# A change to a kernel

A Trainium2 kernel in raw Bass. Each change is traced through the code before it is run; then its result is given, and at the end why.

## The inputs

From the reference program:

~~~python
D_MODEL = 1024
BATCH = 1
SEQ = 512
DEPTH = 1
DEC_BATCH = 1
DEC_SEQ = 1024
PAST_LEN = 128
GRID_W = 64
N_Q_HEADS = 16
N_KV_HEADS = 4
HEAD_DIM = 64
Q_BLOCK = 128
ROPE_THETA = 10000.0
AXIS_DIM = HEAD_DIM // 2
Q_WIDTH = N_Q_HEADS * HEAD_DIM
KV_WIDTH = N_KV_HEADS * HEAD_DIM
SSM_WIDTH = 512
SSM_GROUP = 16
N_SSM_GROUPS = SSM_WIDTH // SSM_GROUP
SSM_STATE = 64
N_DIRECTIONS = 2
STEP_MIN = 1e-3
STEP_MAX = 1e-1
D_FF = 4 * D_MODEL
EPS = 1e-6
IN_WIDTH = Q_WIDTH + 2 * KV_WIDTH + SSM_WIDTH + 2 * D_MODEL
SPLIT_POINTS = (
    Q_WIDTH,
    Q_WIDTH + KV_WIDTH,
    Q_WIDTH + 2 * KV_WIDTH,
    Q_WIDTH + 2 * KV_WIDTH + SSM_WIDTH,
    Q_WIDTH + 2 * KV_WIDTH + SSM_WIDTH + D_MODEL,
)
kernel_name = "hybrid_gated_s5_axial_gqa_encoder"
_drawn_inputs = setup_inputs
def setup_inputs(seed: int = 0) -> dict:
    key = jax.random.key(seed)
    ks = jax.random.split(key, 24)
    f32 = jnp.float32
    def normal(k, shape, scale):
        return jax.random.normal(k, shape, f32) * scale
    n_idx = jnp.arange(SSM_STATE, dtype=f32)
    lam_shape = (DEPTH, N_DIRECTIONS, N_SSM_GROUPS, SSM_STATE)
    return {
        "x_prompt": jax.random.normal(ks[0], (BATCH, SEQ, D_MODEL), f32),
        "x_sample": jax.random.normal(ks[1], (DEC_BATCH, DEC_SEQ, D_MODEL), f32),
        "norm_mix": 1.0 + normal(ks[2], (DEPTH, D_MODEL), 0.02),
        "w_in": normal(ks[3], (DEPTH, D_MODEL, IN_WIDTH), D_MODEL ** -0.5),
        "q_norm": 1.0 + normal(ks[4], (DEPTH, HEAD_DIM), 0.02),
        "k_norm": 1.0 + normal(ks[5], (DEPTH, HEAD_DIM), 0.02),
        "w_attn_proj": normal(ks[6], (DEPTH, Q_WIDTH, D_MODEL), Q_WIDTH ** -0.5),
        "ssm_lambda_re": -0.5 + normal(ks[7], lam_shape, 0.01),
        "ssm_lambda_im": math.pi * n_idx + normal(ks[8], lam_shape, 0.01),
        "ssm_log_step": jax.random.uniform(ks[9], (DEPTH, N_DIRECTIONS, N_SSM_GROUPS), f32,
                                           math.log(STEP_MIN), math.log(STEP_MAX)),
        "ssm_b_re": normal(ks[10], (DEPTH, N_DIRECTIONS, N_SSM_GROUPS, SSM_STATE, SSM_GROUP), SSM_GROUP ** -0.5),
        "ssm_b_im": normal(ks[11], (DEPTH, N_DIRECTIONS, N_SSM_GROUPS, SSM_STATE, SSM_GROUP), SSM_GROUP ** -0.5),
        "ssm_c_re": normal(ks[12], (DEPTH, N_DIRECTIONS, N_SSM_GROUPS, SSM_GROUP, SSM_STATE), SSM_STATE ** -0.5),
        "ssm_c_im": normal(ks[13], (DEPTH, N_DIRECTIONS, N_SSM_GROUPS, SSM_GROUP, SSM_STATE), SSM_STATE ** -0.5),
        "ssm_d": normal(ks[14], (DEPTH, SSM_WIDTH), 1.0),
        "w_glu_a": normal(ks[15], (DEPTH, SSM_WIDTH, D_MODEL), SSM_WIDTH ** -0.5),
        "w_glu_b": normal(ks[16], (DEPTH, SSM_WIDTH, D_MODEL), SSM_WIDTH ** -0.5),
        "w_out": normal(ks[17], (DEPTH, D_MODEL, D_MODEL), D_MODEL ** -0.5),
        "norm_mlp": 1.0 + normal(ks[18], (DEPTH, D_MODEL), 0.02),
        "w_ff1": normal(ks[19], (DEPTH, D_MODEL, D_FF), D_MODEL ** -0.5),
        "w_ff2": normal(ks[20], (DEPTH, D_FF, D_MODEL), D_FF ** -0.5),
    }
def setup_inputs(seed=0):
    import zlib
    import numpy as np
    out = dict(_drawn_inputs(seed))
    spreads = {}
    factors = {'norm_mix': 8.0, 'q_norm': 8.0, 'k_norm': 8.0, 'ssm_lambda_re': 8.0, 'norm_mlp': 3.251}
    for name, (base, spread) in spreads.items():
        noise = np.random.default_rng([zlib.crc32(name.encode()), seed]).standard_normal(out[name].shape)
        drawn = base * np.exp(spread * noise) if base else spread * noise
        out[name] = __import__('jax').numpy.asarray(drawn.astype(out[name].dtype))
    for name, factor in factors.items():
        out[name] = (out[name] * factor).astype(out[name].dtype)
    return out
~~~

## The kernel

This version passes the check below. Parts that the changes do not touch are left out, as marked.

~~~python
import math
from dataclasses import dataclass
from contextlib import ExitStack
import numpy as np
import concourse.bass as bass
from concourse import mybir
ALU = mybir.AluOpType
ACT = mybir.ActivationFunctionType
AX = mybir.AxisListType
F32 = mybir.dt.float32
F32R = mybir.dt.float32r
F16 = mybir.dt.float16
BF16 = mybir.dt.bfloat16
P = 128
D_MODEL = 1024
D_FF = 4096
HEAD = 64
NQ, NKV = 16, 4
LEN_A, LEN_B = 512, 1024
TOK = LEN_A + LEN_B
BLK = 512
NBLK = TOK // BLK
# ... lines 23 to 26 left out
CHUNK = 8
GROUPS, GC, STATE = 32, 16, 64
# ... lines 29 to 43 left out
BATCH = 4
# ... lines 45 to 54 left out
KH = KD // 2
class Stores:
    def __init__(self, nc, ctx):
# ... lines 58 to 62 left out
        self.attention = [sem(f"stored_attention{s}") for s in range(2)]
# ... lines 64 to 81 left out
class Middle:
    def __init__(self, nc, ctx, st):
        sb = lambda name, shape, dt=F32: ctx.enter_context(nc.sbuf_tensor(name, shape, dt))
        sem = lambda name: ctx.enter_context(nc.semaphore(name))
        half = KD * BLK
        block = self.block = [sb(f"block{c}", [P, 2 * half], F32R) for c in range(NBLK)]
        self.x_hi, self.x_lo = ([b[:, i * half:(i + 1) * half].rearrange("p (k n) -> p k n", k=KD) for b in block]
                                for i in range(2))
        keys = NKV * TOK
        halfwords = [b[:].bitcast(F16) for b in block]
        self.k1, self.k2 = (halfwords[i][:, 0:keys].rearrange("p (h n) -> p h n", h=NKV) for i in range(2))
        place = lambda kv, i: halfwords[kv // 2][:, keys + (2 * (kv % 2) + i) * BLK:keys + (2 * (kv % 2) + i + 1) * BLK]
        self.q1, self.q2 = ([place(kv, i) for kv in range(NKV)] for i in range(2))
        first, second = f32(block[0])[:, half:half + 2 * LEN_A], f32(block[2])
        self.v_raw = [[t_of[:, t * n:(t + 1) * n] for t in range(2)] for t_of, n in ((first, LEN_A), (second, LEN_B))]
        self.nmax = [st.stage[1][:, 16 * s:16 * s + BLK // P // 2].bitcast(F16) for s in range(NKV)]
# ... lines 98 to 102 left out
        self.k_first_in = [sem(f"a_k_first_in{s}") for s in range(2)]
        self.k_head_in = sem("a_k_head_in")
        self.k_in = [sem(f"a_k_in{s}") for s in range(2)]
        self.v_in = sem("a_v_in")
        self.v_turned = sem("a_v_turned")
        self.q_in = [sem(f"a_q_in{s}") for s in range(NKV)]
        self.nmax_in = [sem(f"a_nmax_in{s}") for s in range(NKV)]
        self.ones_set = sem("a_ones_set")
        self.max_mm = sem("a_max_mm")
        self.max_found = sem("a_max_found")
# ... lines 113 to 125 stand in the diff
    def turn_v(self, pe, bank, i):
        c, t = divmod(i, 2)
        raw = self.v_raw[0 if c == 0 else 1][t]
        for j in range(4):
            kt = j if c == 0 else 4 * (c - 1) + j
            mm = pe.transpose(bank[:, j * P:(j + 1) * P], raw[:, kt * P:(kt + 1) * P], self.ident[:])
# ... lines 132 to 141 stand in the diff
                     self.nmax[s][:]).then_inc(self.nmax_in[s], 16)
    def max_query(self, kv, j):
        return self.q1[kv].rearrange("d (p j) -> d j p", p=P)[:, j]
class Ahead:
    N_MIX = 6
    def __init__(self, nc, ctx, mid):
        sb = lambda name, shape, dt=F32: ctx.enter_context(nc.sbuf_tensor(name, shape, dt))
        sem = lambda name: ctx.enter_context(nc.semaphore(name))
        with nc.sbuf_tensor("a_v", [P, TOK // P, NKV, V_ROW + HEAD], F16) as self.v:
# ... lines 151 to 156 left out
        self.y_hi, self.y_lo = (sb(f"t_y_{n}", [P, 4, BLK], F32R) for n in ("hi", "lo"))
        self.block = mid.block
        halves = lambda b: [b[:, i * KD * BLK:(i + 1) * KD * BLK].rearrange("p (k n) -> p k n", k=KD) for i in range(2)]
        self.a_hi, self.a_lo = halves(mid.block[0]), halves(mid.block[1])
        self.h_hi, self.h_lo = halves(mid.block[2])
# ... lines 162 to 187 left out
    def load_first(self, sp, mix, c):
        t0, _, lo = self.chunk(c)
        sp.dma_start(f32(lo), mix[t0:t0 + 2, :, 0:BLK].rearrange("k p n -> p k n")).then_inc(self.first_in, 16)
    def high(self, act, c, k):
        _, hi, lo = self.chunk(c)
        act.wait_ge(self.first_in, 16 * self.N_MIX)
        half = act.activation(hi[:, k], f32(lo[:, k]), ACT.Copy)
        if k == 1:
            half.then_inc(self.mixhi_ready, 1)
    def low(self, dve, c, k):
        _, hi, lo = self.chunk(c)
        dve.wait_ge(self.mixhi_ready, c + 1)
        half = dve.tensor_tensor(lo[:, k], f32(lo[:, k]), f32(hi[:, k]), ALU.subtract)
        if k == 1:
            half.then_inc(self.mixlo_ready, 1)
def store_outputs(sp, mix_y, y, b_groups, done, chunk_toks=range(CHUNK)):
    for t in chunk_toks:
        for pos, k0, n in ((0, 0, CH_A), (LEN_A, CH_A, CH_B)):
            sp.dma_start(mix_y[:, b_groups, pos + t * n:pos + (t + 1) * n],
                         y[t * GC:(t + 1) * GC, :, k0:k0 + n]).then_inc(done, 16)
# ... lines 208 to 256 left out
def project(nc, block, st, sh, twice, x_t, w_in, gain, ones_d, qk_gain, head_mean_d, tables_d, lam_d, step_d, b_d, c_d, d_d,
            sign_d, ident_d, proj, roped):
    with ExitStack() as ctx:
# ... lines 260 to 270 left out
        r_words = [sb(f"p1_{n}", [P, 2, BLK]) for n in ("r_hi", "r_lo")]
        r_hi, r_lo = (t[:].rearrange("p s n -> p (s n)")[:, 0:BLK].bitcast(F16).rearrange("p (s n) -> p s n", s=2)
# ... lines 273 to 301 left out
        X_PARTS = ((0, 1, 3, 5, KD), (0, 2, 4, 6, KD), (0, 2, 4, 6, KD))
# ... lines 303 to 316 left out
        stored = st.u_v
# ... lines 318 to 330 left out
        hi_out = [sem(f"p1_hi_out{s}") for s in range(2)]
        lo_out = [sem(f"p1_lo_out{s}") for s in range(2)]
# ... lines 333 to 345 left out
        cols = lambda b: slice(b * BLK, (b + 1) * BLK)
# ... lines 347 to 373 left out
        def _(sp):
            def load_w(m, s):
                sp.dma_start(w_raw[s][:], w_in[m]).then_inc(w_in_s[s], 16)
            def load_x(b, j):
                k0, k1 = X_PARTS[b][j:j + 2]
                sp.dma_start(slots[b][:, k0:k1], x_t[b][:, k0:k1]).then_inc(x_in[b][j], 16)
# ... lines 380 to 405 left out
            wait_read(0, KD)
            sp.dma_start(sh.cc, c_d).then_inc(cc_in, 16)
# ... lines 408 to 415 stand in the diff
                        s = r // NBLK
                        sp.wait_ge(wlo_ready, 2 * i + (s + 3))
                        load_w(2 * i + (s + 4), s)
                    k = r - ROPE_LAG
                    if has(i, k, behind, own):
                        sp.wait_ge(qn_ready, 6 * i + (k + 1))
                        for p in range(2):
# ... lines 423 to 433 stand in the diff
                    sp.wait_ge(evicted, 6 * i + (6 + 3 * s + 3))
                    if i == QK_PAIRS:
                        sp.wait_ge(polar_ready, 5 + s)
                    sp.dma_start(proj[2 * i + s], stage[s][:]).then_inc(stored[s], 16)
            all_pairs(sp, pair)
            for s in range(2):
                sp.wait_ge(hi_out[s], 16 * (NQK // 2))
                sp.wait_ge(lo_out[s], 16 * (NQK // 2))
# ... lines 442 to 445 left out
        def _(act):
# ... lines 447 to 491 left out
            def pair(i, behind, own):
# ... lines 493 to 503 left out
                for r in range(6):
                    k = r - SUM_LAG
                    if has(i, k, behind, own):
                        act.wait_ge(sum_ready, 6 * i + (k + 1))
                        if not first or k >= 2:
                            act.wait_ge(hi_out[k % 2], 48 * i + 16 * (k // 2))
                        act.activation(r_hi[:, k % 2], qn[:, k % 2], ACT.Copy).then_inc(hi_ready, 1)
# ... lines 511 to 541 left out
        def _(pool):
# ... lines 543 to 557 left out
            both = lambda t: (t[:, 0], t[:, 1])
# ... lines 559 to 616 left out
        def _(dve):
# ... lines 618 to 680 left out
            def low_half(i, k):
                n = 6 * i
                dve.wait_ge(hi_ready, n + (k + 1))
                if not (is_first(i) and k < 2):
                    dve.wait_ge(lo_out[k % 2], 48 * i + 16 * (k // 2))
                dve.tensor_tensor(r_lo[:, k % 2], qn[:, k % 2], r_hi[:, k % 2],
                                  ALU.subtract).then_inc(lo_ready, 1)
            def cosine(i, k, kind):
                n, s, tok = 6 * i, k % 2, cols(k % 3)
# ... lines 690 to 697 left out
                dve.tensor_tensor(u, qn[:, s], table[:, 0, tok], ALU.mult).then_inc(cos_ready, 1)
            def sine_sum(i, k):
                n, s, tok = 6 * i, k % 2, cols(k % 3)
                dve.wait_ge(sw_in[s], 96 * i + (32 * (k // 2) + 32))
                dve.tensor_tensor(sw[:, s], sw[:, s], table[:, 1, tok], ALU.mult).then_inc(sin_ready, 1)
                dve.wait_ge(cos_ready, n + (k + 1))
                dve.wait_ge(sin_ready, n + (k + 1))
                dve.tensor_tensor(qn[:, s], stage[k % 6 // 3][:, tok], sw[:, s], ALU.add).then_inc(sum_ready, 1)
# ... lines 706 to 719 left out
            def pair(i, behind, own, kinds=(0, 0), rows=range(6)):
                first = is_first(i)
                for r in rows:
                    s, b = divmod(r, NBLK)
                    dve.wait_ge(summed, 6 * i + (r + 1))
                    if b == 0 and not own and not (isinstance(i, int) and i == QK_PAIRS):
                        dve.wait_ge(stored[s], 16 * i - 16 * QK_PAIRS)
# ... lines 727 to 843 left out
def gates_and_states(nc, block, st, sh, mid, ps, w_in, proj, mix, roped, lag_d, bw_d, done):
    with ExitStack() as ctx:
# ... lines 846 to 902 left out
        stored = st.gates
# ... lines 904 to 907 left out
        cols = lambda c: slice(c * BLK, (c + 1) * BLK)
# ... lines 909 to 925 left out
        def _(sp):
# ... lines 927 to 945 left out
            def load_rows(b):
                after = b.next()
                sp.wait_ge(in_ready, b.times(1, 1))
                for l in range(CHUNK):
                    rows = slice(l * GC, (l + 1) * GC)
                    sp.dma_start(lag_rows[rows], lag_d[l, :, group_slice(after)].rearrange(
                        "x g n -> x (g n)").unsqueeze(0).broadcast_to([GC, 2, W])).then_inc(rows_in.sem, 16)
# ... lines 953 to 958 left out
            for c in range(NBLK):
                sp.sem_inc(stored[c], 16)
            for c in range(NBLK):
# ... lines 962 to 966 left out
                sp.dma_start(proj[GA_T - 1][:, cols(c)], st.stage[1][:, cols(c)]).then_inc(st.u_v[1], 16)
            sp.wait_ge(st.u_v[1], N_UV + 16 * (NBLK - 1))
            def batch(b, first, last):
                def store_gate(r):
                    sp.wait_ge(evicted, b.times(GB, r + 3))
                    sp.dma_start(proj[b.times(2, GA_T + r // NBLK)][:, cols(r % NBLK)],
                                 gate[:, r % 2]).then_inc(stored[r % NBLK], 16)
# ... lines 974 to 988 left out
                if first:
                    load_w(1)
                    rows_out.wait(sp, 16 * (CHUNK + 2 * GROUPS // CHUNK))
# ... lines 992 to 1017 left out
        def _(act):
# ... lines 1019 to 1027 left out
            for s in range(2):
                act.wait_ge(done.hi_out[s], done.n_out)
                act.wait_ge(done.lo_out[s], done.n_out)
# ... lines 1031 to 1044 left out
            def batch(b, first, last):
                def evict(r):
                    act.wait_ge(summed, b.times(GB, r + 1))
                    act.wait_ge(stored[(r - 2) % NBLK], b.times(32, 16 * ((r + 1) // NBLK) + 16))
# ... lines 1049 to 1075 left out
            act.wait_ge(mid.ones_set, NKV)
# ... lines 1077 to 1083 left out
        def _(pool):
# ... lines 1085 to 1122 left out
            for s in range(2):
                pool.wait_ge(done.hi_out[s], done.n_out)
                pool.wait_ge(done.lo_out[s], done.n_out)
# ... lines 1126 to 1135 left out
            for kv in range(NKV):
                pool.wait_ge(summed, BATCHES * GB - 2 + kv // 2)
                pool.memset(mid.q2[kv][HEAD:P], 0.0).then_inc(mid.ones_set, 1)
            pool.memset(mid.k2[HEAD:P, :, 0:LEN_A], 1.0).then_inc(mid.ones_set, 1)
            pool.wait_ge(evicted, BATCHES * GB + 3)
            pool.wait_ge(mid.ones_set, NKV + 1)
        @block.vector
        def _(dve):
# ... lines 1144 to 1234 left out
            for s in range(2):
                dve.wait_ge(done.hi_out[s], done.n_out)
                dve.wait_ge(done.lo_out[s], done.n_out)
# ... lines 1238 to 1241 left out
            before = n_link[0]
# ... lines 1243 to 1255 left out
            for u_ in range(2):
                for j in range(4):
                    dve.wait_ge(mid.max_mm, 4 * u_ + j + 1)
# ... lines 1259 to 1262 left out
        def _(pe):
# ... lines 1264 to 1290 left out
            def batch(b, first, last):
# ... lines 1292 to 1310 left out
                for j in range(BATCH):
                    for x in range(2):
                        rows = in_w[:, x, j] if first else in_rows[x][:, j]
                        mm = pe.matmul(ps[:, S_BANK + j, x * NCH:(x + 1) * NCH], rows, u[b.par][:, j],
# ... lines 1315 to 1328 left out
                    mm.then_inc(t_done, 1)
                for r in (2, 3, 4):
# ... lines 1331 to 1341 stand in the diff
                    elif u_:
                        pe.wait_ge(mid.max_found, 2 + j - 1)
                    pe.matmul(ps[:, first_bank(u_, j)], mid.max_query(u_, j), mid.k1[:, u_, 0:LEN_A],
# ... lines 1345 to 1351 stand in the diff
            pe.wait_ge(mid.max_found, 2 + 4)
            for i in range(2):
# ... lines 1354 to 1356 left out
def attention(nc, block, st, mid, fore, ps, proj, roped, mix_y, mix, mix_t, w_tail):
    with ExitStack() as ctx:
        sb = lambda name, shape, dt=F32: ctx.enter_context(nc.sbuf_tensor(name, shape, dt))
        sem = lambda name: ctx.enter_context(nc.semaphore(name))
        k1, k2, q1, q2, nmax = mid.k1, mid.k2, mid.q1, mid.q2, mid.nmax
        v = fore.v
        v1, v2 = v[:, :, :, 0:HEAD], v[:, :, :, V_ROW:]
        p32 = [sb(f"a_p32{s}", [P, BLK]) for s in range(QKP)]
        p_hi = [t[:].bitcast(BF16).rearrange("p (n half) -> p n half", half=2)[:, :, 1] for t in p32]
        p_lo = [sb(f"a_plo{s}", [P, BLK], F16) for s in range(QKP)]
# ... lines 1367 to 1369 left out
        k_first_in, k_in, ones_set = mid.k_first_in, mid.k_in, mid.ones_set
        v_turned = mid.v_turned
        q_in, nmax_in, max_mm, max_found = mid.q_in, mid.nmax_in, mid.max_mm, mid.max_found
        stored = st.attention
# ... lines 1374 to 1414 left out
        def v_part(table, sq, it, kv, kt):
            return table.get((kv, kt)) if sq is A and isinstance(it, int) and it == 0 else None
        def v_place(t, i):
            c, half = divmod(i, 2)
            return t[:, 4 * c:4 * c + 4, 2 * half:2 * half + 2]
# ... lines 1420 to 1424 left out
        def average(dve, u, s, t):
            bank = ps[:, O_BANK + s, 0:BLK // P * V_ROW].rearrange("p (j c) -> p j c", c=V_ROW)
            dve.reciprocal(inverse[:, s], bank[:, :, HEAD]).then_inc(summed_up, 1)
            dve.wait_ge(summed_up, u + 3)
            dve.tensor_tensor(by_query[t][:, :, s * HEAD:(s + 1) * HEAD], bank[:, :, 0:HEAD],
                              inverse[:, s].unsqueeze(2).broadcast_to([P, BLK // P, HEAD]),
# ... lines 1431 to 1440 left out
            return B if sq is A else None
        @block.sync
# ... lines 1443 to 1457 stand in the diff
                elif g == 2:
# ... lines 1459 to 1473 stand in the diff
                    blk = sq.blk0 + bi
                    def iteration(g, first_g, last_g):
                        it = g + 4 * bi
                        last = last_g and bi == n_blk - 1
                        for kv in range(NKV):
# ... lines 1479 to 1482 left out
                            if not last_g:
                                mid.load_q(sp, roped, kv, g + (4 * kv + 1), blk)
                            elif blk + 1 < NBLK:
                                mid.load_q(sp, roped, kv, 4 * kv, blk + 1)
                            before = pairs_before(sq, it, kv) - 1
                            if kv == 2:
                                store(before, 0, g, blk)
                            elif kv == 0 and not first_g:
                                store(before, 1, g + (2 * NKV - 1), blk)
                            elif kv == 0 and blk:
                                store(before, 1, 3 * NKV - 1, blk - 1)
# ... lines 1494 to 1500 stand in the diff
                        iteration(2, False, False)
                    else:
# ... lines 1503 to 1508 left out
        def _(pool):
            pool.memset(v[:, :, :, HEAD:V_ROW], 1.0).then_inc(ones_set, 1)
            pool.wait_ge(ones_set, NKV + 2)
            pool.memset(k2[HEAD:P, :, LEN_A:TOK], 1.0).then_inc(ones_set, 1)
            pool.wait_ge(ones_set, NKV + 3)
# ... lines 1514 to 1525 left out
            for n in range(4):
                four_steps(FIRST_B + 6 + n)
                part = slice(2 * n, 2 * n + 2)
# ... lines 1529 to 1536 left out
        def _(act):
# ... lines 1538 to 1542 left out
            act.wait_ge(summed_up, 1)
            for c in range(NBLK):
                act.wait_ge(st.gates[c], 16 * (2 * KD) + 16)
# ... lines 1546 to 1552 stand in the diff
                    for kv in range(NKV):
                        for kt in range(sq.n):
                            step = it * (4 * sq.n) + (sq.s0 + kv * sq.n + kt)
# ... lines 1556 to 1563 left out
                            if sq is B and isinstance(it, int) and it == 0 and (kv, kt) in W_HIGH:
                                n = W_HIGH[kv, kt]
                                part = slice(4 * n, 4 * n + 4)
# ... lines 1567 to 1641 left out
        def output(pe, sq, unit, pair, s, kt, step, quad):
# ... lines 1643 to 1648 left out
            rows = [slice(j * P, (j + 1) * P) for j in range(BLK // P)]
            out = [ps[:, O_BANK + s % 2, j * V_ROW:j * V_ROW + HEAD + 1] for j in range(BLK // P)]
            for j in range(BLK // P):
                pe.matmul(out[j], p_hi[kt % QKP][:, rows[j]], v[:, tile, s, 0:HEAD + 1], start=first and j == 0,
                          stop=False, skip_group_check=True)
                pe.matmul(out[j][:, 0:HEAD], p_hi[kt % QKP][:, rows[j]], v2[:, tile, s], start=False,
                          stop=False, skip_group_check=True)
            wait_plo(pe, quad, kt % QKP, False)
            for j in range(BLK // P):
                mm = pe.matmul(out[j], p_lo[kt % QKP][:, rows[j]], v[:, tile, s, 0:HEAD + 1], start=False,
# ... lines 1659 to 1661 left out
        def _(pe):
            pe.sem_inc(pv_done, QKP)
            pe.sem_inc(turned, 2)
            def max_part(sq, u, s, kt):
                per = sq.n // 4
                j, half = divmod(kt, per)
                if half == 0:
                    pe.wait_ge(max_found, 4 * u + (j - 1 if sq is A else j + 1))
                bank = MX_BANK + (j if sq is A else 2 * (j % 2) + half)
                key0 = (sq.kt0 + 4 * half) * P
                mm = pe.matmul(ps[:, bank], mid.max_query(s, j),
                               k1[:, s, key0:key0 + BLK], start=True, stop=True)
                if half == per - 1:
                    mm.then_inc(max_mm, 1)
            for n, sq in enumerate(SEQS):
                pe.wait_ge(k_in[n], (16, 32 + 16 * NKV)[n])
                pe.wait_ge(ones_set, (NKV + 1, NKV + 3)[n])
                def iteration(it, last):
                    for kv in range(NKV):
                        unit = it * 4 + (sq.u0 + kv)
# ... lines 1682 to 1693 stand in the diff
                            pe.wait_ge(exp_done, step + 1)
                            if sq is A and isinstance(it, int) and it == 0 and kv == 0 and kt < 2:
                                pe.wait_ge(max_found, 2 + 4 + 3 + kt)
# ... lines 1697 to 1702 stand in the diff
                                if kv == 0 and kt == LAG:
                                    pe.wait_ge(v2_ready, 1)
                                    pe.wait_ge(ones_set, NKV + 2)
                                if kv == 1 and kt == LAG:
                                    pe.wait_ge(v2_ready, 2)
                                if kv >= 2 and kt < 2:
                                    pe.wait_ge(v2_ready, 2 * kv - 1 + kt)
# ... lines 1710 to 1715 stand in the diff
                            if i is not None:
                                pe.wait_ge(k_in[1], 32)
# ... lines 1718 to 1725 left out
                            elif isinstance(it, int) and it == 0 and kv == 0:
# ... lines 1727 to 1751 left out
LATER = [(0, 0), (0, 1), (1, 0), (1, 1), (2, 0), (2, 1), (3, 0), (3, 1), (3, 2), (4, 0), (4, 1), (4, 2), (4, 3), (5, 0),
# ... lines 1753 to 1806 left out
def tail(nc, block, st, fore, twice, ps, mix, proj, x1_d, normed_d, quart_d, x_t, w_tail, gain, ones_d, y_t,
         mid, last_unit):
    with ExitStack() as ctx, ExitStack() as merge_ctx:
# ... lines 1810 to 1838 left out
        place = [{(c, kt, i): early[12 * kt + 2 * c + i] for c in range(6) for kt in range(KH) for i in range(2)}, {}]
# ... lines 1840 to 1865 left out
        halves = lambda t: [t[0][:, 0:KH], t[0][:, KH:KD], t[1][:, 0:KH], t[1][:, KH:KD]]
# ... lines 1867 to 1870 left out
        LAST_BANK, LAST_PAIR, t_last = 3, NBLK * NQ // 2 - 1, 1
# ... lines 1872 to 1979 left out
        sb_of = lambda it: it.half * 2 * FF_GROUPS + it.n
# ... lines 1981 to 1983 left out
        for i, it in enumerate(f2_items):
            for j in range(2):
                bank, cell = f2_bank(sb_of(it), it.d, j), (it.half, *cell_of(it, j))
# ... lines 1987 to 1989 left out
        def _(sp):
# ... lines 1991 to 2001 left out
                sp.dma_start(g_raw[s][:], gates[s][:, :, 0:BLK]).then_inc(g_in[s], 16)
            next_w(0, 1, 1)
# ... lines 2004 to 2013 stand in the diff
                    sp.wait_ge(sg_ready, b * KD + 1)
                else:
                    sp.wait_ge(mixlo_ready, b * N_MIX + c - 1)
                if c < N_MIX:
                    t0 = chunk(c)[0]
                    sp.dma_start(g_raw[s][:], mix[t0:t0 + 2, :, blk_of(b)].rearrange(
# ... lines 2020 to 2026 left out
            def load_unit(r):
# ... lines 2028 to 2031 left out
                elif r > 3:
# ... lines 2033 to 2068 left out
            def load_later(i):
# ... lines 2070 to 2078 left out
                sp.dma_start(f32(place[1][d, kt, 1]), quart_d[kt, QUARTERS.index(d)]).then_inc(later_in[i % 4].sem, 16)
# ... lines 2080 to 2082 left out
            for b in range(NBLK):
                for m in range(KD):
# ... lines 2085 to 2090 left out
                    elif m == 0:
                        store_x1(b - 1, KD // 2 - 1)
                    elif m >= 4:
# ... lines 2094 to 2105 left out
                        hn_out.wait(sp, 16 * 4 * LAST)
                        load_stage(0)
# ... lines 2108 to 2114 stand in the diff
                        next_w(b, S_2 + m + 1, (m + 1) % 2)
                    elif b < LAST:
# ... lines 2117 to 2120 left out
                    elif m == 0:
# ... lines 2122 to 2125 left out
                    elif m in (1, 3):
                        stage_free(m // 2)
                        load_stage(m // 2 + 2)
                    elif m >= KD - 2:
# ... lines 2130 to 2173 left out
        def _(pool):
# ... lines 2175 to 2180 left out
            for t in range(END):
                if t in feed.first_lows:
                    kt = t - feed.first_lows[0]
                    hi, lo = (place[0][T4, kt, k] for k in range(2))
                    mixed_hi.wait(pool, 6 * KH + kt + 1)
                    pool.tensor_tensor(lo, part(kt, T4), f32(hi), ALU.subtract).then_inc(lo_pool.sem, 1)
                if t in feed.late_lows:
                    i = feed.late_lows[t]
                    hi, lo = (place[1][*LATER[i], k] for k in range(2))
                    mixed_hi.wait(pool, 28 + i + 1)
                    pool.tensor_tensor(lo, f32(lo), f32(hi), ALU.subtract).then_inc(lo_pool.sem, 1)
# ... lines 2192 to 2195 left out
        def _(act):
# ... lines 2197 to 2206 left out
            def f_high(t):
# ... lines 2208 to 2214 left out
                elif d == A22:
# ... lines 2216 to 2219 left out
            def mix_high(kt, c):
# ... lines 2221 to 2224 left out
                act.activation(place[0][c, kt, 0], part(kt, c), ACT.Copy).then_inc(mixed_hi.sem, 1)
            def later_high(i):
                hi, lo = (place[1][*LATER[i], k] for k in range(2))
                later_in[i % 4].wait(act, 16 * (i // 4 + 1))
                act.activation(hi, f32(lo), ACT.Copy).then_inc(mixed_hi.sem, 1)
# ... lines 2230 to 2234 left out
            for b in range(NBLK):
                if b == 0:
                    act.preload_act_table(ACT.Sigmoid)
                for m in range(KD):
# ... lines 2239 to 2245 stand in the diff
                        w_high(b, 2 * m + 2, 0)
                    if b and m == 0:
# ... lines 2248 to 2347 left out
        def _(dve):
# ... lines 2349 to 2354 left out
            def mix_low(b, c, src):
                _, hi, lo = chunk(c)
                dve.wait_ge(mixhi_ready, b * N_MIX + c + 1)
                dve.tensor_tensor(lo, src, f32(hi), ALU.subtract).then_inc(mixlo_ready, 1)
# ... lines 2359 to 2402 left out
            def later_low(i):
                hi, lo = (place[1][*LATER[i], k] for k in range(2))
                mixed_hi.wait(dve, 28 + i + 1)
                dve.tensor_tensor(lo, f32(lo), f32(hi), ALU.subtract).then_inc(mixed_lo.sem, 1)
# ... lines 2407 to 2433 left out
            def evict(t, j):
                it, i = feed.items[t], feed.f2_before[t]
                m, c = cell_of(it, j)
                if it.n < 2 and it.d == 0 and j == 0:
                    x1f_in[it.n].wait(dve, 32 * (it.half + 1))
# ... lines 2439 to 2572 left out
        def _(pe):
# ... lines 2574 to 2614 left out
            for t in range(END):
# ... lines 2616 to 2618 left out
                if it.kind == "f1":
# ... lines 2620 to 2643 left out
                    for k in range(KH):
                        out, last = ps[:, bank, 0:QN], k == KH - 1
                        x_hi, x_lo = place[it.half][d, k, 0], place[it.half][d, k, 1]
# ... lines 2647 to 2653 left out
                else:
                    i, d, sb = feed.f2_before[t], it.d, sb_of(it)
                    pairs = [it.half * FF_PAIRS + 2 * (it.n // 2) + r for r in range(2)]
# ... lines 2657 to 2674 left out
                                           skip_group_check=True)
                        mm.then_inc(f2_done, 1)
# ... lines 2677 to 2683 stand in the diff
    quart_d = scratch("quarters_scratch", [KD // 2, 7, P, HALF // 2])
    with ExitStack() as sems:
        st = Stores(nc, sems)
# ... lines 2687 to 2689 left out
        mid = Middle(nc, mids, st)
        shared = sems.enter_context(ExitStack())
        sh = Shared(nc, shared, mid)
        with nc.Block() as block:
            done = project(nc, block, st, sh, twice, ap["x_t"], ap["w_in_t"], ap["norm_mix_t"], ap["model_mean"],
                           ap["qk_gain"], ap["head_mean"], ap["rope"], ap["lam"], ap["log_step"], ap["ssm_b"],
                           ap["ssm_c"], ap["ssm_d_t"], ap["direction"], ap["identity"], proj, roped)
            banks = bank_use.enter_context(nc.psum_tensor("banks", [P, 8, BLK], F32))
            gates_and_states(nc, block, st, sh, mid, banks, ap["w_in_t"], proj, mix, roped, lag_d, bw_d, done)
            shared.close()
            fore = Ahead(nc, mids, mid)
            last_unit = attention(nc, block, st, mid, fore, banks, proj, roped, by_channel(mix[8:12]),
                                     mix[0:8].rearrange("t p n -> (t p) n").rearrange("(h d) n -> h d n", d=HEAD),
                                     mix, ap["w_tail_t"])
            tail(nc, block, st, fore, twice, banks, mix, proj, x1_d, normed_d, quart_d, ap["x_t"],
# ... lines 2705 to 2770 left out
~~~

## The check

Each version is built for the chip and then run in the instruction-level simulator with its race detector on. The run must end, and the outputs must be finite and agree with the reference within bounds. A version can fail by a data race, a semaphore race, a deadlock, NaN or inf, wrong values, a read of memory that it has not written, or a refusal by the build. The simulator fills memory that was never written with NaN and refuses most reads of bytes that still belong to an earlier tile.

## Change 1, to the kernel above

~~~diff
--- before.py
+++ after.py
@@ -113,13 +113,13 @@
         self.exp_done = sem("a_exp_done")
         self.y_ready = sem("s_y_ready")
     def load_first_keys(self, sp, roped, landed, tok, h0, h1):
-        for rows in (0, HEAD):
-            sp.dma_start(self.k1[rows:rows + HEAD, h0:h1, tok],
-                         roped[0, NQ + h0:NQ + h1, :, tok].rearrange("h d n -> d h n")
+        for h in range(h0, h1):
+            sp.dma_start(self.k1[:, h, tok],
+                         roped[NQ + h, 0, :, tok].unsqueeze(0).broadcast_to([2, HEAD, tok.stop - tok.start])
                          ).then_inc(landed, 16)
     def load_low_keys(self, sp, roped, n, tok, h0, h1):
         sp.dma_start(self.k2[0:HEAD, h0:h1, tok],
-                     roped[1, NQ + h0:NQ + h1, :, tok].rearrange("h d n -> d h n")).then_inc(self.k_in[n], 16)
+                     roped[NQ + h0:NQ + h1, 1, :, tok].rearrange("h d n -> d h n")).then_inc(self.k_in[n], 16)
     def load_v(self, sp, proj, n, tok):
         for t in range(2):
             sp.dma_start(self.v_raw[n][t], proj[V_T + t][:, tok]).then_inc((self.v_in, self.k_in[1])[n], 16)
@@ -132,10 +132,9 @@
         mm.then_inc(self.v_turned, 1)
     def load_q(self, sp, roped, kv, head, blk):
         tok = bass.ds(blk * BLK, BLK)
-        hi, lo = roped[0][head][:, tok], roped[1][head][:, tok]
-        sp.dma_start(self.q1[kv][0:HEAD], hi).then_inc(self.q_in[kv], 16)
-        sp.dma_start(self.q1[kv][HEAD:P], lo).then_inc(self.q_in[kv], 16)
-        sp.dma_start(self.q2[kv][0:HEAD], hi).then_inc(self.q_in[kv], 16)
+        both = roped[head].rearrange("t d n -> (t d) n")
+        sp.dma_start(self.q1[kv], both[:, tok]).then_inc(self.q_in[kv], 16)
+        sp.dma_start(self.q2[kv][0:HEAD], both[0:HEAD, tok]).then_inc(self.q_in[kv], 16)
     def place_max(self, eng, u, s):
         eng.wait_ge(self.max_found, 4 * u + (2 + BLK // P))
         eng.dma_start(self.q2[s][HEAD:HEAD + 1].rearrange("o (p j) -> o p j", p=P),
@@ -408,8 +407,7 @@
             def place(i, k):
                 t = k + 6 if k < 0 else k
                 head = 4 * i + (2 * (t // NBLK) - (4 if k < 0 else 0))
-                return bass.ds(head * HEAD, P), cols(t % NBLK)
-            rows_of = lambda l: roped[l].rearrange("h d n -> (h d) n")
+                return bass.ds(head, 2), cols(t % NBLK)
             def pair(i, behind, own):
                 for r in range(6):
                     if r % NBLK == 2 and not is_last(i):
@@ -423,11 +421,11 @@
                             sp.dma_start(sw[p::2, k % 2], qn[1 - p::2, k % 2]).then_inc(sw_in[k % 2], 16)
                     k = r - SUM_LAG
                     if has(i, k, behind, own):
-                        rows, tok = place(i, k)
+                        heads, tok = place(i, k)
                         sp.wait_ge(hi_ready, 6 * i + (k + 1))
-                        sp.dma_start(rows_of(0)[rows, tok], r_hi[:, k % 2]).then_inc(hi_out[k % 2], 16)
+                        sp.dma_start(roped[heads, 0, :, tok], r_hi[:, k % 2]).then_inc(hi_out[k % 2], 16)
                         sp.wait_ge(lo_ready, 6 * i + (k + 1))
-                        sp.dma_start(rows_of(1)[rows, tok], r_lo[:, k % 2]).then_inc(lo_out[k % 2], 16)
+                        sp.dma_start(roped[heads, 1, :, tok], r_lo[:, k % 2]).then_inc(lo_out[k % 2], 16)
                 if behind and not own:
                     sp.dma_start(bb_in, b_d).then_inc(b_in, 16)
                 for s in range(1 if is_last(i) else 2) if not own else ():
@@ -1331,11 +1329,11 @@
                     gate_tile(b, r)
                 gate_tile(b, 5, first_unit if last else None)
             def first_unit():
-                pe.wait_ge(mid.k_head_in, 32)
+                pe.wait_ge(mid.k_head_in, 16)
                 pe.wait_ge(resp_ready, BATCHES)
                 first_max(0)
             def first_max(u_):
-                pe.wait_ge(mid.q_in[u_], 48)
+                pe.wait_ge(mid.q_in[u_], 32)
                 for j in range(4):
                     if u_ and j < 2:
                         pe.wait_ge(evicted, BATCHES * GB + 2)
@@ -1345,7 +1343,7 @@
                               start=True, stop=True).then_inc(mid.max_mm, 1)
             all_batches(pe, batch)
             outputs(Batch(None, BATCHES - 1), range(BATCH // 2))
-            pe.wait_ge(mid.k_first_in[0], 32)
+            pe.wait_ge(mid.k_first_in[0], 16 * (NKV - 1))
             first_max(1)
             outputs(Batch(None, BATCHES - 1), range(BATCH // 2, BATCH))
             pe.wait_ge(mid.v_in, 32)
@@ -1443,15 +1441,12 @@
         def _(sp):
             def store(pair, t, head, blk):
                 sp.wait_ge(moved, pair + 2)
-                for half in range(2):
-                    sp.dma_start(mix[head + NKV * half][:, bass.ds(blk * BLK, BLK)],
-                                 o[t][half * HEAD:(half + 1) * HEAD]).then_inc(stored[t], 16)
+                sp.dma_start(mix[bass.ds(head, 2, NKV), :, bass.ds(blk * BLK, BLK)],
+                             o[t][:]).then_inc(stored[t], 16)
             last_y = st.stage[1][:, BATCH * NCH:2 * BATCH * NCH].rearrange("p (g k) -> p g k", g=BATCH)
             mid.load_v(sp, proj, 1, slice(LEN_A, TOK))
             sp.wait_ge(mid.y_ready, GROUPS // BATCH + 1)
             def beside(g, kv):
-                if g % 2 == 0:
-                    store_outputs(sp, mix_y, last_y, slice(GROUPS - BATCH, GROUPS), st.y, (2 * g + kv,))
                 if g == 1:
                     sp.wait_ge(v_turned, 6)
                     mid.load_first_keys(sp, roped, k_first_in[1], slice(LEN_A, TOK), kv, kv + 1)
@@ -1459,15 +1454,18 @@
                     mid.load_low_keys(sp, roped, 1, slice(LEN_A, TOK), kv, kv + 1)
                 elif g == 3 and kv < 2:
                     fore.load_w(sp, w_tail, kv)
-            def last_stage(g, kv):
-                if g == 0 and kv == 0:
+            def outputs_out(g, kv):
+                if g in (0, 3):
+                    store_outputs(sp, mix_y, last_y, slice(GROUPS - BATCH, GROUPS), st.y, (kv + (4 if g else 0),))
+            def last_stage(kv):
+                if kv == 0:
                     sp.wait_ge(pv_done, QKP + B.s0)
                     sp.wait_ge(v_turned, 6)
                     sp.wait_ge(st.y, 16 * 2 * CHUNK * (GROUPS // BATCH) + 16)
                     for s in range(2):
-                        sp.wait_ge(stored[s], 32 * (NQ // 4))
-                if g == 0 or kv < 2:
-                    fore.load_first(sp, mix_t, kv if g == 0 else 4 + kv)
+                        sp.wait_ge(stored[s], 16 * (NQ // 4))
+                for c in (kv, 4 + kv)[:2 if kv < 2 else 1]:
+                    fore.load_first(sp, mix_t, c)
             for sq in SEQS:
                 n_blk = sq.iters // 4
                 for bi in range(n_blk):
@@ -1494,7 +1492,9 @@
                             if sq is A:
                                 beside(g, kv)
                             elif bi == 0 and isinstance(g, int):
-                                last_stage(g, kv)
+                                outputs_out(g, kv)
+                            elif bi == 1 and isinstance(g, int) and g == 0:
+                                last_stage(kv)
                     iteration(0, True, False)
                     if sq is A:
                         iteration(1, False, False)
@@ -1546,7 +1546,7 @@
             def move(pair, t, before):
                 act.wait_ge(turned, pair + 3)
                 if not isinstance(before, int) or before:
-                    act.wait_ge(stored[t], 32 * before)
+                    act.wait_ge(stored[t], 16 * before)
                 act.activation(o[t][:], ps[:, O_BANK + 1], ACT.Copy, scale=mid.v_unscale[:, t:t + 1]).then_inc(moved, 1)
             for sq in SEQS:
                 def iteration(it, last):
@@ -1682,12 +1682,9 @@
                         ahead, s_ahead = unit + 2, (kv + 2) % 4
                         sq_ahead = next_seq(sq, last, kv)
                         n_of = lambda k: it + (sq.u0 // 4 + 1 + (1 if k >= NKV else 0))
-                        pe.wait_ge(nmax_in[kv], n_of(kv) * 16)
-                        pe.wait_ge(q_in[kv], n_of(kv) * 48)
+                        pe.wait_ge(q_in[kv], n_of(kv) * 32)
                         if sq_ahead is not sq and sq_ahead:
-                            pe.wait_ge(k_first_in[1], 32 * NKV)
-                        if sq_ahead:
-                            pe.wait_ge(q_in[s_ahead], n_of(kv + 2) * 48)
+                            pe.wait_ge(k_first_in[1], 16 * NKV)
                         for kt in range(sq.n):
                             step = it * (4 * sq.n) + (sq.s0 + kv * sq.n + kt)
                             tile = sq.kt0 + kt
@@ -1697,6 +1694,8 @@
                             out = ps[:, ST_BANK + kt % 2]
                             keys = slice(tile * P, (tile + 1) * P)
                             pe.matmul(out, k1[:, kv, keys], q1[kv][:], start=True, stop=False)
+                            if kt == 0:
+                                pe.wait_ge(nmax_in[kv], n_of(kv) * 16)
                             pe.matmul(out, k2[:, kv, keys], q2[kv][:], start=False,
                                       stop=True).then_inc(scored, 1)
                             if sq is A and isinstance(it, int) and it == 0:
@@ -1710,6 +1709,8 @@
                             if sq is A and isinstance(it, int) and it == 0 and kv == 0 and kt == 0:
                                 pe.wait_ge(mid.y_ready, GROUPS // BATCH + 1)
                             if sq_ahead:
+                                if kt == 0:
+                                    pe.wait_ge(q_in[s_ahead], n_of(kv + 2) * 32)
                                 for part in range(sq_ahead.n // sq.n):
                                     max_part(sq_ahead, ahead, s_ahead, kt * (sq_ahead.n // sq.n) + part)
                             i = v_part(V_TURN, sq, it, kv, kt)
@@ -2004,10 +2005,9 @@
             def last_store():
                 sp.wait_ge(fore.moved, LAST_PAIR + 2)
                 sp.dma_start(ones[:], ones_d).then_inc(const_in, 16)
-                for half in range(2):
-                    sp.dma_start(mix[0:8].rearrange("t p n -> (t p) n").rearrange("(h d) n -> h d n", d=HEAD)
-                                 [NQ - 1 - NKV * (1 - half)][:, TOK - BLK:TOK],
-                                 fore.o[t_last][half * HEAD:(half + 1) * HEAD]).then_inc(st.attention[t_last], 16)
+                sp.dma_start(mix[0:8].rearrange("t p n -> (t p) n").rearrange("(h d) n -> h d n", d=HEAD)
+                             [bass.ds(NQ - 1 - NKV, 2, NKV), :, TOK - BLK:TOK],
+                             fore.o[t_last][:]).then_inc(st.attention[t_last], 16)
             def mix_chunk(b, c):
                 s = c % 2
                 if c < 2:
@@ -2108,7 +2108,7 @@
                 next_w(b, S_2, 0)
                 if b < LAST:
                     for s in range(2):
-                        sp.wait_ge(st.attention[s], 32 * (NQ * NBLK // 4))
+                        sp.wait_ge(st.attention[s], 16 * (NQ * NBLK // 4))
                     mix_chunk(b + 1, 0)
                 for m in range(KD):
                     if m + 1 < KD:
@@ -2239,7 +2239,7 @@
                     s, mm = m % 2, b * KD + m
                     if mm == 1:
                         act.wait_ge(fore.turned, LAST_PAIR + 3)
-                        act.wait_ge(st.attention[t_last], 32 * (LAST_PAIR // 2))
+                        act.wait_ge(st.attention[t_last], 16 * (LAST_PAIR // 2))
                         act.activation(fore.o[t_last], ps[:, LAST_BANK], ACT.Copy,
                                        scale=mid.v_unscale[:, t_last:t_last + 1]).then_inc(fore.moved, 1)
                     if (b, m) != (0, 0):
@@ -2677,7 +2677,7 @@
 def encoder_layer(nc, ap, y_t):
     scratch = lambda name, shape: nc.dram_tensor(name, shape, F32).ap()
     proj = scratch("proj_scratch", [PROJ_T, P, TOK])
-    roped = nc.dram_tensor("roped_scratch", [2, NQ + NKV, HEAD, TOK], F16).ap()
+    roped = nc.dram_tensor("roped_scratch", [NQ + NKV, 2, HEAD, TOK], F16).ap()
     mix = scratch("mix_scratch", [12, P, TOK])
     x1_d, normed_d = scratch("x1_scratch", [KD, P, TOK]), scratch("normed_scratch", [KD, P, TOK])
     lag_d, bw_d = scratch("lags_scratch", [CHUNK, 2, GROUPS, P]), scratch("inputs_scratch", [GC, 2, GROUPS, P])
~~~

### Trace

1. Hunks in order.
 - `load_first_keys`: one DMA per head, source broadcast to [2, 64, n]. `load_low_keys`: index order of `roped`.
 - `load_q`: three DMAs become two (`q1` all 128 partitions, `q2` low 64), on `q_in`.
 - `place`, `hi_out` and `lo_out` stores: `bass.ds(head, 2)` into the new `roped`.
 - PE waits: `k_head_in` 16, `q_in` 32, `k_first_in[0]` 48.
 - `store` in attention: one DMA with head step NKV, 16 per store on `stored[t]`.
 - The last batch's `store_outputs` moves from A g=0,2 to B block 0, g=0,3. `last_stage` moves to B's second block.
 - `move`: 16 * before. PE loop: `nmax_in` and ahead-`q_in` waits move later, and `k_first_in[1]` becomes 64.
 - Tail: `last_store` is one DMA, waits go to 16s. `roped_scratch` becomes [20, 2, 64, 1536].

2. Does the `roped` layout agree between writer and readers? The old rows started at head * 64 and were 128 long, so heads head and head+1. At i=0, k=0, head is 0, so partitions 0-63 go to `roped[0, 0]` and 64-127 to `roped[1, 0]`. At i=5, t=3, head is 18, so heads 18 and 19 of 20. The low half goes to index 1. `load_q` flattens (t d): rows 0-63 are high, rows 64-127 low, exactly the old `q1` halves; `both[0:HEAD]` is high for `q2`. Keys: `roped[NQ + h, 0]` twice fills both halves of `k1`. Every printed use follows the new order, and each store still makes one increment, so the untouched `hi_out`/`lo_out` waits keep their counts.

3. Are the DMA shapes accepted? `r_hi[:, k % 2]` is [128, 512] against [2, 64, 512], with equal element counts in the same order. The printed `place_max` already pairs [1, 128, 4] with [128, 4], so equal rank is not demanded. That is weaker evidence than a split of 128 into 2 x 64. The SBUF side is written with its partitions in dim 0 and only the DRAM side has three dims, so the Trainium skill's DMA rule against stepping partitions in a later SBUF dim is not broken by the access as written. The skill does not say how the builder matches shapes. The source of a DMA may repeat, so the broadcast is legal; the destination names each element once.

4. `bass.ds(head, 2, NKV)`: heads are head and head+4. For t=0, head=g: 0/4 up to 3/7. For t=1, head = g+7: g=1 gives 8 and 12, g=3 gives 10 and 14; after a block, head 11 gives 11 and 15. All lie under 16. An end computed as start + 2*4 would be 19 for head 11, but the last element is 15; whether the builder tests the former is not printed. The old formula in `last_store` gave 11 and 15 too, matching `o` halves 0 and 1.

5. Key counts. `load_first_keys` for one head now gives 16, matching `k_head_in` 16. The old wait of 32 on `k_first_in[0]` fits one call; that call is left out, but head 0 has its own semaphore and heads 1 to 3 make 48 = 16 * (NKV - 1). In A at g=1, kv 0..3 give 4 * 16 = 64 = 16 * NKV. `k_in[1]` takes 2 values and 4 low loads: 32 + 64, as waited.

6. `q_in`. Each load gives 32. Unit 0: `n_of(0)` = 1, wait 32. Unit 2 ahead at unit 0: 32. Unit 4 ahead at unit 2: `n_of(4)` = 2, wait 64, after the second load into slot 0. No printed 48 remains. Both DMAs must land for the full count. The SP waits before a reload stand in left-out lines and are untouched.

7. Does moving `nmax_in` expose anything? The first matmul reads `k1`, `q1[kv]` and writes `ps[:, ST_BANK + kt % 2]` behind `exp_done`. The row written by `place_max` is `q2[s][HEAD]`, read only by the second matmul, which follows the wait at kt=0; kt=1 onward follows in queue order. The next `place_max` of that slot belongs to unit+4, whose maxima PE issues at unit+2, after this unit's scores. Hence no overwrite beneath a read.

8. Does moving the ahead `q_in` wait expose a read? It now stands directly before `max_part` at kt=0, the first reader of the ahead query. `max_part` keeps its own `max_found` wait for MX banks, and the `k_first_in[1]` wait remains at the top for the A-to-B change.

9. `stored` counts. Pair 0 and pair 1 each give 16 on their t. `move` with before = n waits for n stores. Pair 23 has 11 earlier stores on t=1: 16 * 11 = 176, which is `LAST_PAIR // 2` = 11. The end wait is 16 * 12 = 192, and 24 pairs give 12 each. Consistent.

10. `last_stage` now runs with block 1's stores issued. Can its wait for 64 be met by a later store's partial increments? Store 5 on t is issued after `moved`, and that move waited `stored[t]` for 64. So 64 has been reached by stores 1 to 4 alone. Block 1 stores use columns 512-1023, while `load_first` reads 0-511, so they are disjoint.

11. Are all output chunks stored? In B block 0, g=0 gives 0..3 and g=3 gives 4..7. Is g=3 a static call? The call is left out, but the old `last_stage` needed exactly two more loads from one further integer g to reach `N_MIX` = 6, and A's `g == 3` branch points to a final call of 3. Total on `st.y`: 8 batches * 16 DMAs * 16 = 2048 plus 16, the awaited value, and `last_stage` comes a block later. `load_first` chunks: kv=0 gives 0,4; kv=1 gives 1,5; then 2 and 3. Six, 96 total.

12. Does `last_y` survive until B g=3? It lies in `st.stage[1]` from column BATCH*NCH; `nmax` uses columns up to 50 of the same tensor throughout attention, so the tensor stays allocated. The body of `fore.load_w` is left out, so its destination cannot be checked. No printed line writes these columns.

13. Could the later `load_first` starve a consumer? `high` waits for 96. Previously the last load came at iteration 3, so a single-shot consumer comes after that; the new loads come at iteration 4. The consumer's call is left out, and the last iteration or the tail is the natural place. The SP waits there need only PE progress already past.

14. Weighing: all printed counts and layouts close. The riskiest new access is the late read of `last_y` and its mix rows, closed before use by `sp.wait_ge(st.y, 16 * 2 * CHUNK * (GROUPS // BATCH) + 16)`. Residual risk is a builder refusal over shapes or the stepped slice, or an unseen writer of the stage. A pass is expected.

Verdict before the run: it passes the check (chance of passing: 82 in 100).

### Result

The version passed the check. It also gave the right result on a Trainium2 chip.

## Why change 1 passed

A near version deadlocked:

~~~text
DeadlockException: Deadlock detected!
simulate(): machine quiescent with 22 timeline(s) still parked — deadlock:
  Core 0: ACT waits for SP, SP waits for ACT.
  The program has branches, so an instruction said to be still to come may never run.
  Core 0: ACT is stuck at I-6646 (Activation, kernel.py:1547): stored_attention0 (Sem107) is 16 and must be >= 32. 
~~~

From that version to this one (the hunks that bear on the fault; 9 others are left out):

~~~diff
--- before.py
+++ after.py
@@ -1457,13 +1455,16 @@
                 elif g == 3 and kv < 2:
                     fore.load_w(sp, w_tail, kv)
-            def last_stage(g, kv):
-                if g == 0 and kv == 0:
+            def outputs_out(g, kv):
+                if g in (0, 3):
+                    store_outputs(sp, mix_y, last_y, slice(GROUPS - BATCH, GROUPS), st.y, (kv + (4 if g else 0),))
+            def last_stage(kv):
+                if kv == 0:
                     sp.wait_ge(pv_done, QKP + B.s0)
                     sp.wait_ge(v_turned, 6)
                     sp.wait_ge(st.y, 16 * 2 * CHUNK * (GROUPS // BATCH) + 16)
                     for s in range(2):
-                        sp.wait_ge(stored[s], 32 * (NQ // 4))
-                if g == 0 or kv < 2:
-                    fore.load_first(sp, mix_t, kv if g == 0 else 4 + kv)
+                        sp.wait_ge(stored[s], 16 * (NQ // 4))
+                for c in (kv, 4 + kv)[:2 if kv < 2 else 1]:
+                    fore.load_first(sp, mix_t, c)
             for sq in SEQS:
                 n_blk = sq.iters // 4
@@ -1544,5 +1547,5 @@
                 act.wait_ge(turned, pair + 3)
                 if not isinstance(before, int) or before:
-                    act.wait_ge(stored[t], 32 * before)
+                    act.wait_ge(stored[t], 16 * before)
                 act.activation(o[t][:], ps[:, O_BANK + 1], ACT.Copy, scale=mid.v_unscale[:, t:t + 1]).then_inc(moved, 1)
             for sq in SEQS:
@@ -2106,5 +2109,5 @@
                 if b < LAST:
                     for s in range(2):
-                        sp.wait_ge(st.attention[s], 32 * (NQ * NBLK // 4))
+                        sp.wait_ge(st.attention[s], 16 * (NQ * NBLK // 4))
                     mix_chunk(b + 1, 0)
                 for m in range(KD):
@@ -2237,5 +2240,5 @@
                     if mm == 1:
                         act.wait_ge(fore.turned, LAST_PAIR + 3)
-                        act.wait_ge(st.attention[t_last], 32 * (LAST_PAIR // 2))
+                        act.wait_ge(st.attention[t_last], 16 * (LAST_PAIR // 2))
                         act.activation(fore.o[t_last], ps[:, LAST_BANK], ACT.Copy,
                                        scale=mid.v_unscale[:, t_last:t_last + 1]).then_inc(fore.moved, 1)
~~~

The easiest break is the unit of `stored[t]`. `store` now issues one DMA of two heads with `.then_inc(stored[t], 16)`, so each pair adds 16, not 32. `move` must count the same way, and `act.wait_ge(stored[t], 16 * before)` does.

The near version kept `32 * before`. Its message reads "stored_attention0 (Sem107) is 16 and must be >= 32": before = 1, one store landed. That is the second move into `o[0]`, pair 2, which waits for a second increment. The next store on that slot likely sits behind `sp.wait_ge(moved, pair + 2)` for this same move, so ACT waits for SP and SP for ACT. The rule comes from the code's counts and the message; the Trainium skill's DMA page adds that a full 16 means one DMA has landed.

The same unit is corrected elsewhere. `last_stage` waits 16 * 4 = 64 per slot. The tail's move waits 16 * 11 = 176, and its final wait is 16 * 12 = 192, which 24 pairs over two slots supply. The near version's factors of 32 in those places were likely never the first to fail; not run past the deadlock.

The trace in hindsight. Step 9 decided it: it recounted 16 per store against `move`, 176 and 192, exactly where the near version hung. Step 14 named `last_y` as riskiest instead, though that read is not what the near version broke.

Step 13 is false in "The SP waits there need only PE progress already past": `last_stage` also waits for `st.y` at 2048 + 16 = 2064 and `stored[s]` at 64, which are DMA completions, the latter behind ACT's `moved`. Its view of the consumer was a guess from left-out calls. Steps 5, 11 and 12 also leaned on left-out calls or bodies.

The pass settles the doubts of steps 3, 4 and 12: the [2, 64, n] shapes and the stepped slice ending at 15 are accepted, and `last_y` survives.

To carry over. When several DMAs on one semaphore are merged into one, recount every wait on that semaphore, in every engine and later phase, against the new increment per store.
